# A change to a kernel

A Trainium2 kernel in raw Bass. Each change is traced through the code before it is run; then its result is given, and at the end why.

## The inputs

From the reference program:

~~~python
D_MODEL = 2048
BATCH = 1
SEQ = 256
DEPTH = 2
CTX_LEN = 256
GRID_W = 64
Q_BLOCK = 128
ROPE_THETA = 10000.0
EPS = 1e-6
GQA_HEADS = 8
GQA_KV_HEADS = 2
GQA_GROUP = GQA_HEADS // GQA_KV_HEADS
GQA_HEAD_DIM = 128
GQA_WIDTH = GQA_HEADS * GQA_HEAD_DIM
MLA_HEADS = 8
MLA_NOPE_DIM = 128
MLA_ROPE_DIM = 64
MLA_QK_DIM = MLA_NOPE_DIM + MLA_ROPE_DIM
MLA_V_DIM = 128
MLA_Q_RANK = 512
MLA_KV_RANK = 512
MLA_WIDTH = MLA_HEADS * MLA_V_DIM
D_MIX = GQA_WIDTH + MLA_WIDTH
IN_SIZES = (GQA_WIDTH, GQA_KV_HEADS * GQA_HEAD_DIM, GQA_KV_HEADS * GQA_HEAD_DIM, GQA_WIDTH,
            MLA_Q_RANK, MLA_KV_RANK, MLA_ROPE_DIM, MLA_WIDTH)
D_IN = GQA_WIDTH + 2 * GQA_KV_HEADS * GQA_HEAD_DIM + GQA_WIDTH + MLA_Q_RANK + MLA_KV_RANK + MLA_ROPE_DIM + MLA_WIDTH
DEPTH_2 = 1
CHUNK = 64
Q_BLOCK_2 = 2 * CHUNK
MIX_WIDTH = D_MODEL
ATTN_WIDTH = MIX_WIDTH // 2
ATTN_HEADS = 8
ATTN_HEAD_DIM = ATTN_WIDTH // ATTN_HEADS
LRU_WIDTH = MIX_WIDTH - ATTN_WIDTH
LRU_BLOCKS = 8
CONV_WIDTH = 4
def setup_inputs(seed=0):
    out = dict(first_inputs(seed))
    for name, value in second_inputs(seed + 1).items():
        if name != "x":
            out[name + "_2"] = value
    return out
def setup_inputs(seed=0):
    import zlib
    import numpy as np
    out = dict(_drawn_inputs(seed))
    spreads = {}
    factors = {'b_ada': 5.084,
     'norm_g': 8.0,
     'q_gain': 8.0,
     'k_gain': 8.0,
     'cq_gain': 8.0,
     'ckv_gain': 8.0,
     'conv_b_2': 3.819,
     'lru_b_a_2': 38.438,
     'lru_b_x_2': 8.0,
     'g_attn_out_2': 2.913,
     'g_lru_out_2': 3.094}
    for name, (base, spread) in spreads.items():
        noise = np.random.default_rng([zlib.crc32(name.encode()), seed]).standard_normal(out[name].shape)
        drawn = base * np.exp(spread * noise) if base else spread * noise
        out[name] = __import__('jax').numpy.asarray(drawn.astype(out[name].dtype))
    for name, factor in factors.items():
        out[name] = (out[name] * factor).astype(out[name].dtype)
    return out
~~~

## The kernel

This version passes the check below. Parts that the changes do not touch are left out, as marked.

~~~python
from contextlib import ExitStack
import numpy as np
import concourse.bass as bass
from concourse import mybir
F32 = mybir.dt.float32
F32R = mybir.dt.float32r
U32 = mybir.dt.uint32
ALU = mybir.AluOpType
ACT = mybir.ActivationFunctionType
AX_X = mybir.AxisListType.X
P = 128
D = 2048
DC = D // P
S = 256
T2 = 2 * S
DEPTH = 2
EPS = 1e-6
HEADS = 8
# ... lines 19 to 26 left out
PANEL = TILES * P
GRID_W = 64
THETA = 10000.0
LRU_C = 8.0
TOPK = 16
EARLY = 4
EARLY_STEPS = 2 * TOPK
EARLY_SLOTS = 3
DENSE_SLOTS = 4
PE_ROWS = (1, 3, 5, 9, 11, 13)
QUARTER = TOPK // 4
DOT_SEMS = 8
DVE_ROWS = tuple(j for j in range(TOPK) if j not in PE_ROWS)
# ... lines 40 to 42 left out
CTX, LAT = 0, 1
GQA_SCALE = float(HD) ** -0.5
MLA_SCALE = float(HD + ROPE_D) ** -0.5
COLS = {}
# ... lines 47 to 53 stand in the diff
NCOLS = _n
CONSTS = {}
# ... lines 56 to 60 left out
NCONSTS = _n
ADA = [3 * DC] * DEPTH + [6 * DC]
ADA0 = [0, 3 * DC, 6 * DC]
N_ADA = sum(ADA)
COND = 2 * DC
# ... lines 66 to 71 left out
def make_plan():
    panels = [(0, "ada", i) for i in range(COND)]
    for layer in range(DEPTH):
        first = (("k", 2), ("v", 2), ("kr", 1), ("q", 8)) if layer else (("q", 8), ("k", 2), ("v", 2), ("kr", 1))
        for kind, n in first + (("cq", 4), ("ckv", 4), ("g", 16), ("uqr", 1), ("uqn", 2), ("ukn", 2), ("uv", 2), ("out", DC)):
            panels += [(layer, kind, i) for i in range(n)]
    panels += [(2, "f", 0)] + [(2, "lx", i) for i in range(8)]
    for i in range(HEADS):
        panels += [(2, "q", i)] + [(2, "lru", 0)] * (i == 0) + [(2, "k", i), (2, "v", i)]
    panels += [(2, "ly", i) for i in range(8)]
# ... lines 82 to 88 stand in the diff
        def sb(name, shape, dt=F32):
            return ctx.enter_context(nc.sbuf_tensor(name, shape, dt))
        def sem(name):
            return ctx.enter_context(nc.semaphore(name))
        psum = ctx.enter_context(nc.psum_tensor("psum", [P, 8, 512], F32))
        HL = 0
        HALF = DC * T2
        AR = HL + 2 * HALF
# ... lines 97 to 102 left out
        memr = sb("memr", [P, CACT + 2 * D - AR])
        base_r = nc.sbuf_base - 4 * (CACT + 2 * D)
# ... lines 105 to 110 stand in the diff
            if len(shape) == 2:
                v = v.rearrange("p (a b) -> p a b", a=shape[0])
            if len(shape) == 3:
                v = v.rearrange("p (a b c) -> p a b c", a=shape[0], b=shape[1])
            return v
# ... lines 116 to 152 left out
        consts = sb("consts", [P, NCONSTS])
        bada = sb("bada", [P, N_ADA])
        bf = sb("bf", [P, 1])
        ones = sb("ones", [P, P])
        eps_t = sb("eps_t", [P, 1])
        mod = sb("mod", [P, N_ADA, 2])
        scl = sb("scl", [P, DC, 2])
        junk = sb("junk", [P, D], mybir.dt.bfloat16)
        sq = sb("sq", [P, 3, T2])
# ... lines 162 to 170 left out
        stat = sb("stat", [P, 3, 4])
        def col(name, i=0):
            return cols[:, COLS[name] + i:COLS[name] + i + 1]
        def con(name, w):
            return consts[:, CONSTS[name]:CONSTS[name] + w]
        ident = con("ident", P)
# ... lines 177 to 182 left out
        x_out = sem("x_out")
# ... lines 184 to 204 left out
        evac = {"V": sem("evac_dve"), "A": sem("evac_act")}
        sq_ready = sem("sq_ready")
        sq_used = sem("sq_used")
# ... lines 208 to 234 left out
        idx_ready = sem("idx_ready")
        row_in = [sem(f"row_in{i}") for i in range(15)]
        row_added = sem("row_added")
        row_multiplied = sem("row_multiplied")
# ... lines 239 to 243 left out
        vs_ready = sem("vs_ready")
# ... lines 245 to 251 stand in the diff
        stages = []
        totals = dict(out=0, V=0, A=0, N=0, sq=0, ms=0, swap=0, unit=0, head=0, xn=0, ada=0, xh=0, xl=0, md=0, half=0, gate=0)
# ... lines 254 to 258 left out
        def stage(kind, **kw):
            st = dict(kind=kind, n0=dict(totals), k=len(stages), **kw)
            stages.append(st)
            return st
        def gemm(first, n, make):
# ... lines 264 to 370 left out
        X = region(AR, DC, T2)
        for layer in range(DEPTH):
# ... lines 373 to 495 left out
            first_x["panels"] = summed["ahead"] // 2
            g += DC
# ... lines 498 to 504 stand in the diff
        LXW = S + 3
        lx = region(AR, 8, LXW)
        hs = region(AR, 8, S)
        at = AR + 8 * LXW
# ... lines 509 to 516 left out
        m_hi, m_lo = split_view("m_hi", B, DC, S), split_view("m_lo", B + DC * S, DC, S)
        sq_flat = sq[:, :, :].rearrange("p a b -> p (a b)")
# ... lines 519 to 525 stand in the diff
                   gain=[("final_g", c) for c in range(DC)], streams=[(slice(0, S), LAT)], a=ADA0[2], **halves)])
# ... lines 527 to 537 left out
        mix = gemm(g, 42, in2)
# ... lines 539 to 548 left out
        mixed = stage("mixed", engines=("pe", "act", "dve"))
        mix["groups"] = mixed["groups"] = []
        for first, gain in ((0, "g_attn"), (8, "g_lru")):
# ... lines 552 to 556 left out
        X2, H2 = region(AR, DC, S), region(AR + 4096, DC, S)
# ... lines 558 to 565 left out
        summed["regain"] = [(X2[:, out_chunk(i), :], out_chunk(i)) for i in range(DC)]
        g += DC
# ... lines 568 to 573 stand in the diff
        queries = gemm(g, DC, pqp)
        g += DC
        hx = region(AR + 8192, D)
        add(queries, [dict(turn=[H2[:, 4 * b + j, 0:P] for j in range(4)], eng="VA"[b % 2], act=ACT.Copy,
                           dst=hx[:, 512 * b:512 * b + 512]) for b in range(4)])
# ... lines 579 to 589 left out
        def dense(p, at):
            group, part = divmod(p[2], 4)
            o = dict(x=(l_hi, l_lo), eng="A" if part == 3 else "N", dense=p[2])
            if part == 3:
                by_token = dots.rearrange("(t e) o -> t (e o)", e=N_EXP)
# ... lines 595 to 600 stand in the diff
        st["upto"], st["outs"][0]["after"] = queries["k"], [keys["outs"][-1]]
# ... lines 602 to 609 stand in the diff
                st["next"] = mix["next"] = next(s_ for s_ in stages[st["k"]:] if s_["kind"] == "gemm")
# ... lines 611 to 621 left out
        def begin(eng, me, st):
            upto = st["norm"]["k"] if me == "pe" and "norm" in st else st.get("after", st["k"])
            if "upto" in st and (me == "pe" or me in ("act", "dve") and "choose" in st):
                upto = st["upto"]
            if me in ("act", "dve") and st.get("seam"):
                upto = 0
            if me != "sp" and ("follows" in st or "quad" in st) or me == "pe" and "after_split" in st:
                upto = 0
            for e in ("pe", "act", "dve"):
                if e != me and ended(e, upto):
                    eng.wait_ge(done[e], ended(e, upto))
            n_in = [sum(s["kind"] == "load_x" and s["part"] == i for s in stages[:st["k"]]) for i in range(2)]
            n_out = sum(s["kind"] == "store_x" for s in stages[:st["k"]])
            n_g = sum(s["kind"] == "load_g" for s in stages[:st["k"]])
            for i in range(2):
                if n_in[i] and st["kind"] == "norm" and me in ("dve", "act"):
                    eng.wait_ge(x_in[i], 16 * n_in[i])
            if n_g and me == "dve" and st["kind"] == "attend":
                st["gates_in"] = 16 * n_g
            if n_out and me in ("act", "dve") and st["kind"] == "gemm":
                eng.wait_ge(x_out, 16 * n_out)
        def bank(n):
            return psum[:, n, :]
# ... lines 645 to 677 left out
        def _(sp):
# ... lines 679 to 703 left out
            for st in stages:
                if st["kind"] == "load_x":
# ... lines 706 to 709 left out
                    if nout:
                        sp.wait_ge(x_out, 16 * nout)
# ... lines 712 to 716 left out
                elif st["kind"] == "load_g":
# ... lines 718 to 720 left out
                    for i in sorted(set(gate_slot[:n_gates])):
                        sp.wait_ge(g_out[i], 16 * gate_slot[:n_gates].count(i))
                    sp.dma_start(st["x"], gstore.rearrange("p (c t) -> p c t", c=DC)[:, c0:c1, :]).then_inc(g_in, 16)
                elif st["kind"] == "load_c2":
                    begin(sp, "sp", st)
                    sp.dma_start(cact[:, 0, :], cvec[2:3, :].broadcast_to([P, D])).then_inc(c2_in, 16)
                elif st["kind"] == "store_x":
# ... lines 728 to 738 stand in the diff
                        sp.dma_start(X0[:, 4 * b:4 * b + 4, :], x_all[:, 4 * b:4 * b + 4, :]).then_inc(x0_in[b], 16)
                    for n in range(COND):
                        if n == 4:
                            sp.dma_start(consts[:, :], consts_d).then_inc(const_in, 16)
                            sp.dma_start(bada[:, :], bada_d).then_inc(const_in, 16)
                            sp.dma_start(bf[:, :], bf_d).then_inc(const_in, 16)
                            for i in range(COND, COND + QUAD):
                                sp.dma_start(raw_at(i, PANEL)[:, 0:PANEL // 2], panels[i][:, 0:PANEL // 2]).then_inc(quad_in, 16)
                        if n == 14:
                            for i in range(COND, COND + QUAD):
                                sp.dma_start(raw_at(i, PANEL)[:, PANEL // 2:], panels[i][:, PANEL // 2:]).then_inc(w_in_s[slot_of[i]], 16)
                        if cond_before[n]:
                            sp.wait_ge(cond_used, cond_before[n][-1] + 1)
                        sp.dma_start(region(cond_at[cond_slot[n]], PANEL), panels[n]).then_inc(cond_in[cond_slot[n]], 16)
# ... lines 753 to 779 left out
            sp.wait_ge(x_out, 16 * nout)
        peer_st = next(s for s in stages if s["kind"] == "peer")
        LATE = 2 * HEADS - EARLY
        row_at = dense_at + [CACT] + [WHL + D * i for i in range(4)] + [ADAR, ADAR + D, AR + 8192] + [HL + D * (i + 1) for i in range(3)]
        row_views = [region(at, D) for at in row_at]
        NSLOT = len(row_at)
# ... lines 786 to 789 left out
        idx = region(AR + 10240, 2 * HEADS, TOPK).bitcast(U32)
# ... lines 791 to 801 stand in the diff
            small_at[0] += int(np.prod(shape))
# ... lines 803 to 827 left out
        def _(pool):
# ... lines 829 to 880 left out
            def row(m, j):
                r = m * TOPK + j
                if r >= NSLOT:
                    used, count = row_free(r - NSLOT)
# ... lines 885 to 917 left out
            row(0, 13)
# ... lines 919 to 931 stand in the diff
            if isinstance(n, int):
                return s_[:, n, :]
            return s_[:, bass.ds(n, 1), :].rearrange("p a b -> p (a b)")
        def pe_inside(pe, st, step):
            for gr in st["inside"]:
                for j, at in enumerate(gr.get("sum_at", ())):
# ... lines 938 to 942 left out
                    pe.wait_ge(sq_ready, n + 1)
                    pe.matmul(bank(SUM_BANK)[:, 0:w], ones[:, :], sq[:, n % 2, 0:w], start=j == 0,
                              stop=j == len(gr["x"]) - 1).then_inc(sq_used, 1)
# ... lines 946 to 954 left out
        def pe_gemm(pe, st):
# ... lines 956 to 992 left out
        def pe_dense(pe, st, o):
# ... lines 994 to 996 left out
            if part == 0 and group >= 2:
                pe.wait_ge(evac["A"], st["outs"][o["dense"] - 5]["ev"] + 1)
# ... lines 999 to 1010 left out
                ins.then_inc(out_full if half else half_used, 1)
# ... lines 1012 to 1018 stand in the diff
                    pe.wait_ge(evac[outs[o["n"] - 4]["eng"]], outs[o["n"] - 4]["ev"] + 1)
# ... lines 1020 to 1110 left out
        def pe_stats(pe, gr, first=0, end=None):
# ... lines 1112 to 1255 left out
        def pe_attend(pe, st):
# ... lines 1257 to 1293 left out
            for i in range(len(us) + 3):
# ... lines 1295 to 1297 left out
                    turn(us[i - 2])
# ... lines 1299 to 1346 stand in the diff
        def raw_panel(g):
# ... lines 1348 to 1351 left out
        def paced(st, part, taken, first=None):
# ... lines 1353 to 1561 left out
            def squares(gr):
                if not gr.get("summed"):
                    act_squares(act, gr)
            def root(gr):
                act_root(act, gr, chain)
# ... lines 1567 to 1694 left out
            def taken(o):
                p_ = o["n"] - st["outs"][0]["n"]
                evict(o)
                if p_ == 1:
                    act_forget(act, chain)
                if unit_at(p_ - 1):
                    exps(unit_at(p_ - 1))
                if unit_at(p_ - 2):
                    copy(unit_at(p_ - 2))
                if p_ == gates_done + 2:
                    act.wait_ge(gates_ready, 1)
                    act.activation(lru_e, ga, ACT.Exp)
                    act.activation(lru_t, ga, ACT.Tanh).then_inc(th_ready, 1)
                if p_ == gates_done + 5:
                    act.wait_ge(gates_ready, 3)
                    act.activation(lru_t, lru_t, ACT.Sqrt, scale=-1.0).then_inc(bs_ready, 1)
                if LY0 + 2 <= p_ < LY0 + 5:
                    for c in range(3 * (p_ - LY0 - 2), min(3 * (p_ - LY0 - 1), HEADS)):
                        act_square2(act, 0, c)
                if p_ == LY0 + 5:
                    act_root2(act, 0, chain)
                if p_ >= LY0 + 5:
                    for c in range(3 * (p_ - LY0 - 5), min(3 * (p_ - LY0 - 4), 7)):
                        act_square2(act, 1, c)
                if p_ == LY0 + 6:
                    act_rounded2(act, 0)
                    for i in range(2):
                        act_half(act, st["next"]["outs"][0], i)
# ... lines 1723 to 1732 left out
        CHOICES = {}
# ... lines 1734 to 1737 left out
        def act_early(act, k_):
            n, step = divmod(k_, EARLY_STEPS)
            unit, piece = CHOICES.get(k_, (None, None))
# ... lines 1741 to 1745 left out
        def dve_early(dve, k_, chain):
            n, step = divmod(k_, EARLY_STEPS)
            unit, piece = CHOICES.get(k_, (None, None))
# ... lines 1749 to 1761 left out
        def early_rows_of(dve, n, step):
            r = 2 * TOPK * n + step
            row = early_rows[:, r % EARLY_SLOTS, :]
# ... lines 1765 to 1772 left out
            else:
                j = step - TOPK
                dve.wait_ge(early_used, r)
                if n == 0 and j == 0:
                    dve.tensor_scalar(yacc[:, 0, :], row, coef[:, j:j + 1], None, ALU.mult).then_inc(early_used, 1)
# ... lines 1778 to 1783 stand in the diff
                act.wait_ge(dots_in[p % DOT_SEMS], 16 * QUARTER * (p // DOT_SEMS + 1))
# ... lines 1785 to 1819 stand in the diff
            def chain(ins):
                link[0] += 1
                ins.then_inc(act_link, 1)
                act.wait_ge(act_link, link[0])
# ... lines 1824 to 1827 left out
            for st in stages:
# ... lines 1829 to 1835 stand in the diff
            if a in (2 * DC, ADA0[2]):
                dve.wait_ge(cvec_ready, 1 + (a == ADA0[2]))
# ... lines 1838 to 1844 left out
            dve.tensor_scalar(mod[:, a, ns], mod[:, a, ns], bada[:, a:a + 1], None, ALU.add).then_inc(ada_used, 1)
# ... lines 1846 to 1903 left out
            def taken(o):
                if "regain" in st:
                    if o is st["outs"][0]:
                        regained(0)
                        regained(1)
                    if o["n"] - st["outs"][0]["n"] + 2 < DC:
                        regained(o["n"] - st["outs"][0]["n"] + 2)
                if "step" in o:
                    dve_inside(dve, st, o["step"], chain)
                if o["eng"] == "V":
                    dve.wait_ge(out_full, o["n"] + 1)
                    b = bank(o["bank"])
                    if "resid" in o:
                        if "part" in o:
                            n_in = sum(s_["kind"] == "load_x" and s_["part"] == o["part"] for s_ in stages[:st["k"]])
                            dve.wait_ge(x_in[o["part"]], 16 * n_in)
                        for x, (a0, a1), gate in o["resid"]:
                            ins = dve.scalar_tensor_tensor(x, b[:, a0:a1], gate, x, ALU.mult, ALU.add)
                    else:
                        a0, a1 = out_width(o)
                        src = b[:, a0:a1]
                        if "view" in o:
                            src = src.rearrange(o["view"], d=P, **({"i": 2} if " i " in o["view"] else {}))
                        ins = dve.tensor_copy(o["dst"], src)
                    ins.then_inc(evac["V"], 1)
                p_ = o["n"] - st["outs"][0]["n"]
                if p_ < len(st.get("split", ())):
                    x, hi, lo_, n = st["split"][p_]
                    dve.wait_ge(xh_ready, n + 1)
                    dve.tensor_tensor(lo_, x, hi.bitcast(F32), ALU.subtract)
                if "ropes" in st and p_ in ROPE_TURNS:
                    rotate(dve, st["ropes"][ROPE_TURNS.index(p_)], chain)
                for j in range(o["ada"]):
                    ada_chunk(dve, o["ada0"] + j, chain)
                if "sides" in st and p_ == SIDES_AT:
                    one_side(dve, st["sides"], chain)
# ... lines 1940 to 2033 left out
                dve.tensor_scalar(sv[:, 1:2], sv[:, 0:1], -u["scale"], None, ALU.mult).then_inc(max_ready, 1)
# ... lines 2035 to 2082 left out
            chain(dve.tensor_scalar(lt, cols[:, COLS["lam"]:COLS["lam"] + 8], -1.0, 0.0, ALU.mult, ALU.max))
# ... lines 2084 to 2103 left out
                dve.tensor_tensor(m_lo[:, gr["first"] + c, :], Y[:, gr["first"] + c, :],
                                  m_hi[:, gr["first"] + c, :].bitcast(F32), ALU.subtract).then_inc(xl_ready, 1)
# ... lines 2106 to 2164 left out
            def taken(o):
                p_ = o["n"] - st["outs"][0]["n"]
                if unit_at(p_ - 2):
                    normalise(unit_at(p_ - 2))
                if unit_at(p_ - 1):
                    maximum(unit_at(p_ - 1))
                if p_ == 0:
                    chain(dve.memset(lx[:, :, 0:3], 0.0))
                if p_ == 1:
                    dve_forget_logits(dve, chain)
                if p_ == 3:
                    dve_forget_sums(dve, chain)
                if 2 <= p_ < 10:
                    dve_conv(dve, p_ - 2, chain)
                if p_ + 1 in head_place:
                    forget_columns(head_place[p_ + 1])
                if p_ - 2 in head_place:
                    values_turned(head_place[p_ - 2])
                if p_ - 5 in head_place:
                    take(head_place[p_ - 5])
                recurrence(p_ - gates_done - 2)
                if p_ >= LY0 + 1:
                    dve_gated(dve, p_ - LY0 - 1)
                if p_ == LY0 + 6:
                    scaled, _ = dve_scaled2(dve, 0, chain)
                    for c in range(8):
                        scaled(c)
                    dve_normed2(dve, 0)
                    for i in range(2):
                        dve_half(dve, st["next"]["outs"][0], i)
                if p_ == LY0 + 7:
                    _, remainder = dve_scaled2(dve, 0, chain)
                    for c in range(8):
                        remainder(c)
# ... lines 2199 to 2230 left out
        def choose_experts(dve, n, link):
# ... lines 2232 to 2243 left out
            dve.tensor_copy(eidx[:, n, :], abf[:, 1, :]).then_inc(idx_ready, 1)
# ... lines 2245 to 2247 left out
        sums_dve = psum[:, 4:8, :].rearrange("p b n -> p (b n)")
        sums_pe = psum[:, 0:4, :].rearrange("p b n -> p (b n)")
        def dve_peer(dve, st, chain):
            def coefficients(p):
                m, k = divmod(p, TOPK // QUARTER)
                part = slice(QUARTER * k, QUARTER * k + QUARTER)
# ... lines 2254 to 2265 stand in the diff
                    row, by = row_views[r % NSLOT], late_coefs[:, m, j:j + 1]
# ... lines 2267 to 2273 stand in the diff
                    if p + 1 < 4 * LATE:
                        coefficients(p + 1)
                    if m + 2 < LATE:
                        if p % 4 < 2:
                            choose_keys(dve, EARLY + m + 2, p % 4, chain)
                        if p % 4 == 2:
# ... lines 2280 to 2285 stand in the diff
                    chain(dve.tensor_tensor(yacc[:, t, :], sums_dve, yacc[:, t, :], ALU.add))
# ... lines 2287 to 2315 stand in the diff
            def chain(ins):
                link[0] += 1
                ins.then_inc(dve_link, 1)
                dve.wait_ge(dve_link, link[0])
            dve.memset(ones[:, :], 1.0).then_inc(setup_done, 1)
            dve.memset(eps_t[:, :], EPS).then_inc(setup_done, 1)
# ... lines 2322 to 2325 left out
            for st in stages:
# ... lines 2327 to 2333 stand in the diff
    return w[:, oc * P:oc * P + P].reshape(k // P, P, P).transpose(1, 0, 2)
def _rope_tables(dim):
    rows = S // GRID_W
    row = np.repeat(np.arange(rows, dtype=np.float32), GRID_W)
    col = np.tile(np.arange(GRID_W, dtype=np.float32), rows)
# ... lines 2339 to 2343 left out
    return np.tile(np.concatenate([c, c]), (reps, 1)), np.tile(np.concatenate([-s_, s_]), (reps, 1))
# ... lines 2345 to 2363 left out
def _arrays(i):
# ... lines 2365 to 2369 left out
    panels = []
    for layer in range(DEPTH):
# ... lines 2372 to 2382 left out
        for _, kind, n in [p for p in make_plan() if p[0] == layer]:
# ... lines 2384 to 2398 left out
    for _, kind, n in [p for p in make_plan() if p[0] == 2]:
# ... lines 2400 to 2410 left out
    panels = np.stack([p.reshape(P, PANEL) for p in panels])
    ada = np.concatenate([np.ascontiguousarray(w.T).reshape(-1, P, D) for w in
# ... lines 2413 to 2415 left out
    xin = x.T.reshape(DC, P, T2).transpose(1, 0, 2).reshape(P, DC * T2)
    cvec = np.stack([f["c_ctx"], f["c"][0], f["c_2"][0]])
    cols = np.zeros((P, NCOLS), np.float32)
    for name, a in (("norm_g", f["norm_g"]), ("final_g", f["final_g"]), ("q_gain", f["q_gain"]), ("k_gain", f["k_gain"]), ("cq_gain", f["cq_gain"]),
# ... lines 2420 to 2431 stand in the diff
    nc = _bacc.Bacc("TRN2", target_bir_lowering=False, num_devices=1)
    arrays, args = {}, []
    for name, a in _arrays(inputs).items():
# ... lines 2435 to 2442 stand in the diff
~~~

## The check

Each version is built for the chip and then run in the instruction-level simulator with its race detector on. The run must end, and the outputs must be finite and agree with the reference within bounds. A version can fail by a data race, a semaphore race, a deadlock, NaN or inf, wrong values, a read of memory that it has not written, or a refusal by the build. The simulator fills memory that was never written with NaN and refuses most reads of bytes that still belong to an earlier tile.

## Change 1, to the kernel above

~~~diff
--- before.py
+++ after.py
@@ -47,7 +47,7 @@
 _n = 0
 for _name, _w in (("norm_g", DEPTH * DC), ("final_g", DC), ("q_gain", DEPTH), ("k_gain", DEPTH), ("cq_gain", DEPTH * RC),
                   ("ckv_gain", DEPTH * RC), ("g_mix", DC), ("conv_w", 32), ("conv_b", 8), ("b_a", 8),
-                  ("b_x", 8), ("lam", 8), ("g_attn", 8), ("g_lru", 8), ("g_ffn", DC), ("g_final", DC),
+                  ("b_x", 8), ("lam", 8), ("g_attn", 8), ("g_lru", 8), ("g_ffn", DC),
                   ("cvec", 2 * DC)):
     COLS[_name] = _n
     _n += _w
@@ -82,7 +82,7 @@
     for kind, n in (("out", DC), ("pq", DC), ("pk", 1), ("u", N_EXP // P)):
         panels += [(2, kind, i) for i in range(n)]
     return panels
-def build(nc, panels, ada, xin, cvec, cols_d, consts_d, bada_d, bf_d, peer_u, peer_v, out):
+def build(nc, panels, ada, xin, cvec, cols_d, consts_d, bada_d, bf_d, peer_u, peer_v, gfin_d, out):
     plan = make_plan()
     ctx = ExitStack()
     with ctx:
@@ -105,6 +105,7 @@
         xstore = nc.dram_tensor("xstore", [P, DC * S], F32).ap()
         dots = nc.dram_tensor("dots", [N_EXP * S, 1], F32).ap()
         gstore = nc.dram_tensor("gstore", [P, DC * T2], F32).ap()
+        gate2_d = nc.dram_tensor("gate2_d", [1, D], F32).ap()
         def region(off, *shape):
             n = int(np.prod(shape))
             v = memh[:, off:off + n] if off < AR else memr[:, off - AR:off - AR + n]
@@ -245,7 +246,11 @@
         wexp_ready = sem("wexp_ready")
         gelu_ready = sem("gelu_ready")
         dve_link = sem("dve_link")
-        fin_root, fin_scaled = sem("fin_root"), sem("fin_scaled")
+        gain_in, gate2_out, gate2_in = sem("gain_in"), sem("gate2_out"), sem("gate2_in")
+        x_turned, x_back = sem("x_turned"), sem("x_back")
+        fin_gated, fin_taken, fin_squared = sem("fin_gated"), sem("fin_taken"), sem("fin_squared")
+        fin_gained, fin_root = sem("fin_gained"), sem("fin_root")
+        fin_scaled = {"V": sem("fin_scaled_dve"), "A": sem("fin_scaled_act")}
         act_link = sem("act_link")
         done = {e: sem(f"{e}_stage_done") for e in ("pe", "act", "dve")}
         setup_done = sem("setup_done")
@@ -498,7 +503,7 @@
             if layer == DEPTH - 1:
                 for o in summed["outs"]:
                     o["gained"] = ("final_g", out_chunk(o["n"] - summed["outs"][0]["n"]))
-            stage("store_x", x=X, engines=("sp",))
+            stage("store_x", x=X, gate=layer == DEPTH - 1, engines=("sp",))
         X = X[:, :, S:T2]
         H = region(HL + DC * S, DC, S)
         B = HL + HALF
@@ -519,7 +524,6 @@
         prob2 = [sq_flat[:, S * i:S * i + S] for i in range(2)]
         squares2 = [sq_flat[:, S * i:S * i + S] for i in range(2, 6)]
         rinv2 = probT2[:, 0, :]
-        fin_rinv = sq_flat[:, 0:S]
         halves = dict(hi=[l_hi[:, c, :] for c in range(DC)], lo=[l_lo[:, c, :] for c in range(DC)])
         stage("scale", g="g_mix", gi=0, a=ADA0[2], streams=(LAT,), engines=("dve",), seam=True)
         norm([dict(x=[X[:, c, :] for c in range(DC)], w=D, y=[H[:, c, :] for c in range(DC)], summed=summed, fused=True,
@@ -568,6 +572,7 @@
         stage("scale", g="g_ffn", gi=0, a=ADA0[2] + 3 * DC, streams=(LAT,), engines=("dve",), seam=True)
         norm([dict(x=[X2[:, c, :] for c in range(DC)], w=D, y=[H2[:, c, :] for c in range(DC)],
                    streams=[(slice(0, S), LAT)], a=ADA0[2] + 3 * DC, summed=summed, **halves)])
+        stage("load_gain", engines=("sp",))
         pq = region(B, DC, S)
         def pqp(p, at):
             return [dict(x=(l_hi, l_lo), w=S, eng="A", act=ACT.Copy, dst=pq[:, p[2], :])]
@@ -595,6 +600,10 @@
                 o["store"] = [by_token[P * t:P * t + P, 512 * group:512 * group + 512] for t in range(2)]
             return [o]
         yacc = region(B, 2, D)
+        xrow = region(AR, 2, D)
+        gate_row = region(B + 4096, D)
+        gain_rows = [consts[:, 0:512], consts[:, 512:1024], junk[:, 0:1024].bitcast(F32), junk[:, 1024:2048].bitcast(F32)]
+        gain_halves = [consts[:, 0:1024], junk[:, :].bitcast(F32)]
         st = gemm(g, N_EXP // P, dense)
         st["early"] = True
         st["ahead"], keys["then"], queries["feeds"] = 4, st, st
@@ -602,8 +611,8 @@
         g += N_EXP // P
         assert g == len(plan)
         stage("peer", engines=("pe", "act", "dve"))
-        final = stage("final", engines=("pe", "act", "dve"), sq0=totals["sq"])
-        stage("store_out", x=X2, engines=("sp",))
+        stage("load_gate", engines=("sp",))
+        stage("store_out", engines=("sp",))
         assert totals["ada"] == N_ADA - 2 * DC, totals
         for st in stages:
             if st["kind"] == "mixed":
@@ -728,11 +737,26 @@
                     begin(sp, "sp", st)
                     sp.dma_start(xstore.rearrange("p (c t) -> p c t", c=DC), st["x"][:, :, S:T2]).then_inc(x_out, 16)
                     nout += 1
+                    if st["gate"]:
+                        a = ADA0[2] + 5 * DC
+                        with nc.allow_non_contiguous_dma(reason="one column of the gates becomes a row"):
+                            sp.dma_start(gate2_d.rearrange("o (c p) -> p (o c)", p=P),
+                                         mod[:, a:a + DC, LAT:LAT + 1].rearrange("p a b -> p (a b)")).then_inc(gate2_out, 16)
+                elif st["kind"] == "load_gain":
+                    begin(sp, "sp", st)
+                    for i in range(2):
+                        sp.dma_start(gain_halves[i], gfin_d[0:1, 1024 * i:1024 * i + 1024].broadcast_to([P, 1024])).then_inc(gain_in, 16)
+                elif st["kind"] == "load_gate":
+                    sp.wait_ge(gate2_out, 16)
+                    sp.wait_ge(idx_ready, HEADS)
+                    sp.dma_start(gate_row, gate2_d.broadcast_to([P, D])).then_inc(gate2_in, 16)
                 elif st["kind"] == "store_out":
-                    for c in range(0, DC, 4):
-                        sp.wait_ge(fin_scaled, c + 4)
-                        sp.dma_start(out.rearrange("p (c t) -> p c t", c=DC)[:, c:c + 4, :], st["x"][:, c:c + 4, :]).then_inc(x_out, 16)
-                        nout += 1
+                    sp.wait_ge(fin_scaled["A"], 1)
+                    sp.dma_start(out[0:P, :], yacc[:, 0, :]).then_inc(x_out, 16)
+                    for b, e, n in ((2, "V", 1), (0, "A", 2), (3, "V", 2), (1, "A", 3)):
+                        sp.wait_ge(fin_scaled[e], n)
+                        sp.dma_start(out[P:S, 512 * b:512 * b + 512], yacc[:, 1, 512 * b:512 * b + 512]).then_inc(x_out, 16)
+                    nout += 5
                 elif st["kind"] == "opening":
                     x_all = xin.rearrange("p (c t) -> p c t", c=DC)
                     for b in range(X_PARTS):
@@ -791,11 +815,15 @@
         eidx = region(AR + 10496, 2 * HEADS, TOPK).bitcast(U32)
         early_st = next(s for s in stages if s.get("early"))
         early_rows = region(ADAR, EARLY_SLOTS, D)
+        pe_rows = [PE_ROWS] * (LATE - 1) + [()]
+        dve_rows = [DVE_ROWS] * (LATE - 1) + [tuple(range(TOPK))]
+        pe_before = [len(PE_ROWS) * m for m in range(LATE)]
+        dve_before = [len(DVE_ROWS) * m for m in range(LATE)]
         def row_free(r):
             m, j = divmod(r, TOPK)
-            if j in PE_ROWS:
-                return row_multiplied, m * len(PE_ROWS) + PE_ROWS.index(j) + 1
-            return row_added, m * len(DVE_ROWS) + DVE_ROWS.index(j) + 1
+            if j in pe_rows[m]:
+                return row_multiplied, pe_before[m] + pe_rows[m].index(j) + 1
+            return row_added, dve_before[m] + dve_rows[m].index(j) + 1
         small_at = [AR + 4096]
         def small(*shape, dt=F32):
             v = region(small_at[0], *shape)
@@ -919,13 +947,11 @@
             row(0, 14)
             asked = 3 * QUARTER
             for r in range(NSLOT, TOPK * LATE):
-                for d in range(asked, min(asked + (2 if r < NSLOT + QUARTER else 1), TOPK * LATE)):
+                for d in range(asked, min(asked + (2 if r < NSLOT + QUARTER or 0 <= r - TOPK * (LATE - 1) < QUARTER else 1), TOPK * LATE)):
                     dot(*divmod(d, TOPK))
                     asked += 1
                 row(*divmod(r, TOPK))
         coef_ready = sem("coef_ready")
-        fin_copied, fin_added = sem("fin_copied"), sem("fin_added")
-        fin_turned, fin_taken = sem("fin_turned"), sem("fin_taken")
         tokens = con("token", 2 * HEADS).rearrange("p (n o) -> p n o", o=1)
         one_t = sb("one_t", [P, 1])
         def one_unit(s_, n):
@@ -1012,7 +1038,7 @@
         PAIR_LAG = 4
         def keep_warm(pe, n):
             for _ in range(n):
-                pe.matmul(bank(7)[:, 0:S], ones[:, :], con("cos", S), start=True, stop=True, skip_group_check=True)
+                pe.matmul(bank(7)[:, 0:S], ones[:, :], con("swap2", 2 * P), start=True, stop=True, skip_group_check=True)
         def pe_pair(pe, first, second, chunks):
             for o in (first, second):
                 if o["n"] >= 4:
@@ -1299,48 +1325,31 @@
                 if i >= 3:
                     values(us[i - 3])
         def pe_peer(pe, st):
+            for t in range(2):
+                for c in range(DC):
+                    ins = pe.transpose(bank(4 * t + c // 4)[:, P * (c % 4):P * (c % 4) + P], X2[:, c, P * t:P * t + P], ident)
+            ins.then_inc(x_turned, 1)
+            pe.wait_ge(x_back, 4)
             for m in range(LATE):
                 t, first = (EARLY + m) // HEADS, m in (0, HEADS - EARLY)
                 if first and t:
                     pe.wait_ge(half_summed, t)
-                for i, j in enumerate(PE_ROWS):
-                    r, q = m * TOPK + j, m * len(PE_ROWS) + i
+                for i, j in enumerate(pe_rows[m]):
+                    r, q = m * TOPK + j, pe_before[m] + i
                     pe.wait_ge(diag_ready, q + 1)
                     pe.wait_ge(row_in[r % NSLOT], 16 * (r // NSLOT + 1))
                     for b in range(4):
                         ins = pe.matmul(bank(b), diags[:, q % DIAGS, :], row_views[r % NSLOT][:, 512 * b:512 * b + 512],
                                         start=first and i == 0,
-                                        stop=(EARLY + m) % HEADS == HEADS - 1 and i == len(PE_ROWS) - 1)
+                                        stop=m in (HEADS - EARLY - 1, LATE - 2) and i == len(PE_ROWS) - 1)
                     ins.then_inc(row_multiplied, 1)
-        def pe_final(pe, st):
-            def squares(c):
-                n = st["sq0"] + c
-                pe.wait_ge(sq_ready, n + 1)
-                pe.matmul(bank(4)[:, 0:S], ones[:, :], squares2[n % 4], start=c == 0, stop=c == DC - 1).then_inc(sq_used, 1)
-            for c2 in range(DC // 2):
-                if c2 % 2 == 0:
-                    pe.wait_ge(fin_added, c2 // 2 + 1)
-                if c2 < 4:
-                    pe.wait_ge(fin_copied, c2 + 1)
-                else:
-                    pe.wait_ge(fin_taken, 2 * (c2 - 3))
-                for i in range(2):
-                    for t in range(2):
-                        ins = pe.transpose(bank(c2 % 4)[:, S * i + P * t:S * i + P * t + P],
-                                           yacc[:, t, P * (2 * c2 + i):P * (2 * c2 + i) + P], ident)
-                ins.then_inc(fin_turned, 1)
-                if c2 >= 2:
-                    squares(2 * c2 - 4)
-                    squares(2 * c2 - 3)
-            for c in range(DC - 4, DC):
-                squares(c)
         @block.tensor
         def _(pe):
             pe.wait_ge(setup_done, 3)
             for st in stages:
                 if "pe" in st["engines"]:
                     begin(pe, "pe", st)
-                    {"gemm": pe_mix if "mix" in st else pe_gemm, "mixed": pe_mixed, "norm": pe_norm, "opening": pe_opening, "attend": pe_attend, "peer": pe_peer, "final": pe_final}[st["kind"]](pe, st)
+                    {"gemm": pe_mix if "mix" in st else pe_gemm, "mixed": pe_mixed, "norm": pe_norm, "opening": pe_opening, "attend": pe_attend, "peer": pe_peer}[st["kind"]](pe, st)
                     pe.drain().then_inc(done["pe"], 1)
         lam_t = sb("lam_t", [P, 2, 8])
         fm = sb("fm", [P, S])
@@ -1778,6 +1787,8 @@
                     return
                 dve.scalar_tensor_tensor(yacc[:, 0, :], row, coef[:, j:j + 1], yacc[:, 0, :],
                                          ALU.mult, ALU.add).then_inc(early_used, 1)
+        FIRST_HALF = ((4, 3), (6, 0), (8, 0))
+        SQUARED_AT = 7
         def act_peer(act, st, chain):
             def weigh(p):
                 m, k = divmod(p, TOPK // QUARTER)
@@ -1785,35 +1796,53 @@
                 a = late_act[:, m, QUARTER * k:QUARTER * k + QUARTER]
                 act.activation(a, a, ACT.Gelu_apprx_tanh).then_inc(late_gelu, 1)
                 act.wait_ge(late_coef, p + 1)
-                for i, j in enumerate(PE_ROWS):
+                for i, j in enumerate(pe_rows[m]):
                     if j // QUARTER != k:
                         continue
-                    q = m * len(PE_ROWS) + i
+                    q = pe_before[m] + i
                     if q >= DIAGS:
                         act.wait_ge(row_multiplied, q - DIAGS + 1)
                     act.activation(diags[:, q % DIAGS, :], ident, ACT.Identity,
                                    scale=late_coefs[:, m, j:j + 1]).then_inc(diag_ready, 1)
+            def root(total, t):
+                r = stat[:, 2, t:t + 1]
+                chain(act.activation(r, total, ACT.Ln, bias=eps_t[:, :], scale=1.0 / D))
+                act.activation(r, r, ACT.Exp, scale=-0.5).then_inc(fin_root, 1)
+                act.wait_ge(fin_root, t + 1)
+            act.wait_ge(x_turned, 1)
+            for b in range(4):
+                act.activation(xrow[:, 0, 512 * b:512 * b + 512], bank(b), ACT.Copy).then_inc(x_back, 1)
             weigh(0)
             for m in range(LATE):
                 for k in range(1, 4):
                     weigh(4 * m + k)
+                if m == SQUARED_AT:
+                    act.wait_ge(fin_taken, 1)
+                    act.activation(yacc[:, 0, :], xrow[:, 0, :], ACT.Square, accum_out=stat[:, 1, 0:1]).then_inc(fin_squared, 1)
+                if m + 3 == LATE:
+                    act.preload_act_table_set("natural_log_exp_and_others")
                 if m + 2 < LATE:
                     act_wexp(act, EARLY + m + 2)
+                if m + 3 == LATE:
+                    act.wait_ge(fin_squared, 1)
+                    root(stat[:, 1, 0:1], 0)
                 if m + 1 < LATE:
                     weigh(4 * m + 4)
-        def act_final(act, st, chain):
+                if m + 3 == LATE:
+                    act.wait_ge(fin_gained, 1)
+                    act.activation(yacc[:, 0, :], xrow[:, 0, :], ACT.Copy, scale=stat[:, 2, 0:1]).then_inc(fin_scaled["A"], 1)
+            act.preload_act_table_set("natural_log_exp_and_others")
             for b in range(4):
-                act.activation(yacc[:, 1, 512 * b:512 * b + 512], bank(b), ACT.Copy).then_inc(fin_copied, 1)
-            act.preload_act_table_set("natural_log_exp_and_others")
-            for c in range(DC):
-                n = st["sq0"] + c
-                act.wait_ge(fin_taken, c + 1)
-                if c >= 4:
-                    act.wait_ge(sq_used, n - 3)
-                act.activation(squares2[n % 4], X2[:, c, :], ACT.Square).then_inc(sq_ready, 1)
-            act.wait_ge(sq_used, st["sq0"] + DC)
-            chain(act.activation(fin_rinv, bank(4)[:, 0:S], ACT.Ln, bias=eps_t[:, :], scale=1.0 / D))
-            act.activation(fin_rinv, fin_rinv, ACT.Exp, scale=-0.5).then_inc(fin_root, 1)
+                act.wait_ge(fin_taken, b + 2)
+                act.activation(sq_flat[:, 0:512] if b % 2 else sq_flat[:, 512:1024], xrow[:, 1, 512 * b:512 * b + 512], ACT.Square,
+                               accum_out=stat[:, 0, b:b + 1]).then_inc(fin_squared, 1)
+            act.wait_ge(fin_squared, 5)
+            chain(act.activation(sq_flat[:, 1024:1028], stat[:, 0, 0:4], ACT.Copy, accum_out=stat[:, 1, 1:2]))
+            root(stat[:, 1, 1:2], 1)
+            for b in range(2):
+                act.wait_ge(fin_gained, b + 2)
+                z = yacc[:, 1, 512 * b:512 * b + 512]
+                act.activation(z, z, ACT.Copy, scale=stat[:, 2, 1:2]).then_inc(fin_scaled["A"], 1)
         @block.scalar
         def _(act):
             link = [0]
@@ -1829,7 +1858,7 @@
                 if "act" in st["engines"]:
                     begin(act, "act", st)
                     {"gemm": act_mix if "mix" in st else act_gemm, "mixed": act_mixed, "norm": act_norm, "opening": act_opening, "attend": act_attend,
-                     "peer": act_peer, "final": act_final}[st["kind"]](act, st, chain)
+                     "peer": act_peer}[st["kind"]](act, st, chain)
                     act.drain().then_inc(done["act"], 1)
         def ada_chunk(dve, n, chain):
             a = n + 2 * DC
@@ -2254,12 +2283,31 @@
                 dve.wait_ge(late_gelu, p + 1)
                 dve.tensor_tensor(late_coefs[:, m, part], late_act[:, m, part], wgt[:, EARLY + m, part],
                                   ALU.mult).then_inc(late_coef, 1)
+            def first_half(piece):
+                if piece == 0:
+                    dve.wait_ge(gate2_in, 16)
+                    dve.tensor_tensor(yacc[:, 0, :], yacc[:, 0, :], gate_row, ALU.mult).then_inc(fin_gated, 1)
+                if piece == 1:
+                    dve.wait_ge(x_back, 4)
+                    dve.wait_ge(fin_gated, 1)
+                    dve.tensor_tensor(xrow[:, 0, :], yacc[:, 0, :], xrow[:, 0, :], ALU.add).then_inc(fin_taken, 1)
+                if piece == 2:
+                    dve.wait_ge(gain_in, 32)
+                    dve.wait_ge(fin_squared, 1)
+                    for i in range(2):
+                        x = xrow[:, 0, 1024 * i:1024 * i + 1024]
+                        ins = dve.tensor_tensor(x, x, gain_halves[i], ALU.mult)
+                    ins.then_inc(fin_gained, 1)
+            dve.wait_ge(x_turned, 1)
+            for b in range(4):
+                ins = dve.tensor_copy(xrow[:, 1, 512 * b:512 * b + 512], bank(4 + b))
+            chain(ins)
             coefficients(0)
             for m in range(LATE):
                 t, first = (EARLY + m) // HEADS, m in (0, HEADS - EARLY)
-                for i, j in enumerate(DVE_ROWS):
+                for i, j in enumerate(dve_rows[m]):
                     r = m * TOPK + j
-                    p, place_ = 4 * m + j // QUARTER, [j_ // QUARTER for j_ in DVE_ROWS[:i]].count(j // QUARTER)
+                    p, place_ = 4 * m + j // QUARTER, [j_ // QUARTER for j_ in dve_rows[m][:i]].count(j // QUARTER)
                     if place_ == 0:
                         dve.wait_ge(late_coef, p + 1)
                     dve.wait_ge(row_in[r % NSLOT], 16 * (r // NSLOT + 1))
@@ -2267,7 +2315,7 @@
                     if first and i == 0:
                         dve.tensor_scalar(sums_dve, row, by, None, ALU.mult).then_inc(row_added, 1)
                     else:
-                        dve.wait_ge(row_added, m * len(DVE_ROWS) + i)
+                        dve.wait_ge(row_added, dve_before[m] + i)
                         dve.scalar_tensor_tensor(sums_dve, row, by, sums_dve, ALU.mult, ALU.add).then_inc(row_added, 1)
                     if place_ != 1:
                         continue
@@ -2280,6 +2328,12 @@
                             choose_pairs(dve, EARLY + m + 2, chain)
                         if p % 4 == 3:
                             choose_experts(dve, EARLY + m + 2, chain)
+                    if (m, p % 4) in FIRST_HALF:
+                        first_half(FIRST_HALF.index((m, p % 4)))
+                    if p == 4 * (LATE - 1):
+                        dve.wait_ge(row_added, dve_before[m] + i + 1)
+                        dve.wait_ge(row_multiplied, pe_before[m])
+                        chain(dve.tensor_tensor(sums_dve, sums_dve, sums_pe, ALU.add))
                 if EARLY + m == HEADS - 1:
                     dve.wait_ge(row_added, (m + 1) * len(DVE_ROWS))
                     dve.wait_ge(row_multiplied, (m + 1) * len(PE_ROWS))
@@ -2287,29 +2341,25 @@
                     ins = dve.tensor_tensor(yacc[:, t, :], sums_pe, yacc[:, t, :], ALU.add)
                     ins.then_inc(half_summed, 1)
                     dve.wait_ge(half_summed, 1)
-        def dve_final(dve, st, chain):
-            def added(b):
-                dve.wait_ge(fin_copied, b + 1)
-                y = yacc[:, 1, 512 * b:512 * b + 512]
-                dve.tensor_tensor(y, bank(4 + b), y, ALU.add).then_inc(fin_added, 1)
-            def taken(c2):
-                dve.wait_ge(fin_turned, c2 + 1)
-                for i in range(2):
-                    c = 2 * c2 + i
-                    dve.scalar_tensor_tensor(X2[:, c, :], bank(c2 % 4)[:, S * i:S * i + S],
-                                             mod[:, ADA0[2] + 5 * DC + c, LAT:LAT + 1], X2[:, c, :],
-                                             ALU.mult, ALU.add).then_inc(fin_taken, 1)
-            added(0)
-            added(1)
-            for c2 in range(DC // 2):
-                taken(c2)
-                if c2 in (0, 2):
-                    added(2 + c2 // 2)
-            dve.wait_ge(fin_root, 1)
-            for c in range(DC):
-                dve.wait_ge(fin_taken, c + 1)
-                dve.scalar_tensor_tensor(X2[:, c, :], X2[:, c, :], col("g_final", c), fin_rinv, ALU.mult,
-                                         ALU.mult).then_inc(fin_scaled, 1)
+            z = [yacc[:, 1, 512 * b:512 * b + 512] for b in range(4)]
+            x = [xrow[:, 1, 512 * b:512 * b + 512] for b in range(4)]
+            def gated(b):
+                dve.tensor_tensor(z[b], bank(4 + b), gate_row[:, 512 * b:512 * b + 512], ALU.mult).then_inc(fin_gated, 1)
+            def taken(b):
+                dve.wait_ge(fin_gated, b + 2)
+                dve.tensor_tensor(x[b], z[b], x[b], ALU.add).then_inc(fin_taken, 1)
+            dve.wait_ge(row_added, dve_before[-1] + TOPK)
+            gated(0)
+            for b in range(4):
+                if b < 3:
+                    gated(b + 1)
+                taken(b)
+            for b in range(2):
+                dve.tensor_tensor(z[b], x[b], gain_rows[b], ALU.mult).then_inc(fin_gained, 1)
+            dve.wait_ge(fin_root, 2)
+            for b in range(2, 4):
+                dve.scalar_tensor_tensor(z[b], x[b], stat[:, 2, 1:2], gain_rows[b], ALU.mult,
+                                         ALU.mult).then_inc(fin_scaled["V"], 1)
         @block.vector
         def _(dve):
             link = [0]
@@ -2327,7 +2377,7 @@
                 if "dve" in st["engines"]:
                     begin(dve, "dve", st)
                     {"opening": dve_opening, "scale": dve_scale, "mixed": dve_mixed, "gemm": dve_mix if "mix" in st else dve_gemm, "norm": dve_norm, "attend": dve_attend,
-                     "peer": dve_peer, "final": dve_final}[st["kind"]](dve, st, chain)
+                     "peer": dve_peer}[st["kind"]](dve, st, chain)
                     dve.drain().then_inc(done["dve"], 1)
 def _panel(w, oc):
     k = w.shape[0]
@@ -2420,12 +2470,12 @@
                     ("ckv_gain", f["ckv_gain"]), ("g_mix", f["g_mix_2"]), ("conv_w", f["conv_w_2"][0]),
                     ("conv_b", f["conv_b_2"]), ("b_a", f["lru_b_a_2"]), ("b_x", f["lru_b_x_2"]), ("lam", f["lru_lambda_2"]),
                     ("g_attn", f["g_attn_out_2"]), ("g_lru", f["g_lru_out_2"]), ("g_ffn", f["g_ffn_2"]),
-                    ("g_final", f["g_final_2"]),
                     ("cvec", np.stack([f["c_ctx"].reshape(DC, P), f["c"][0].reshape(DC, P)], axis=1))):
         a = a.reshape(-1, P)
         cols[:, COLS[name]:COLS[name] + len(a)] = a.T
     return dict(panels=panels, ada=ada, xin=xin, cvec=cvec, cols=cols, consts=_consts(), bada=bada,
-                bf=np.tile(f["b_f_2"].reshape(HEADS, 1), (P // HEADS, 1)), peer_u=f["peer_u_2"][0], peer_v=f["peer_v_2"][0])
+                bf=np.tile(f["b_f_2"].reshape(HEADS, 1), (P // HEADS, 1)), peer_u=f["peer_u_2"][0], peer_v=f["peer_v_2"][0],
+                gfin=f["g_final_2"].reshape(1, D))
 def kernel(**inputs):
     import concourse.bacc as _bacc
     from concourse.bass_utils import run_bass_kernel_spmd as _run
@@ -2435,8 +2485,7 @@
         a = np.ascontiguousarray(a)
         arrays[f"in_{name}_dram"] = a
         args.append(nc.dram_tensor(f"in_{name}_dram", a.shape, mybir.dt.from_np(a.dtype), kind="ExternalInput").ap())
-    out = nc.dram_tensor("out_0_dram", (P, DC * S), F32, kind="ExternalOutput").ap()
+    out = nc.dram_tensor("out_0_dram", (S, D), F32, kind="ExternalOutput").ap()
     build(nc, *args, out)
     r = _run(nc, [arrays], core_ids=[0])
-    got = r.results[0]["out_0_dram"].reshape(P, DC, S)
-    return np.ascontiguousarray(got.transpose(2, 1, 0)).reshape(1, S, D)
+    return np.ascontiguousarray(r.results[0]["out_0_dram"]).reshape(1, S, D)
~~~

### Trace

1. Hunks in order.
   - `g_final` leaves `cols`, and `gfin_d` and DRAM `gate2_d` appear.
   - Semaphores are replaced, and `fin_scaled` becomes a pair.
   - `store_x` gains `gate`. `load_gain` and `load_gate` are new stages; `final` goes.
   - New views are `xrow` (AR, 4096 columns), `gate_row` (B+4096), `gain_rows` and `gain_halves` (over `consts` and `junk`).
   - SP gets a gate column store, two gain loads, a gate row load and five output stores.
   - `pe_rows`/`dve_rows` give all 16 rows of the last unit to DVE. Pool asks for dots slightly earlier.
   - `keep_warm` reads `swap2`.
   - PE transposes `X2` into banks 0–7. ACT and DVE copy back, finish token half 0 inside the loop, then half 1.
   - The output is token-major.

2. Sizes. HALF = 16*512 = 8192, so B = HL+8192. `yacc` covers B to B+4096 and `gate_row` B+4096 to B+6144. The row slots at `HL + D * (i + 1)` end at HL+8192, below B. `dense_at` and the holders of B+4096 are left out. SP waits `idx_ready` for 8, which is raised inside the peer stage when unit 7 is chosen (m=1). DVE's `begin` for that stage already waited for PE and ACT to end every earlier stage.

3. Turning the residual. `xrow` and `X2` share AR to AR+4096. Can a copy-back overwrite chunks still to be transposed? PE sets `x_turned` on the 32nd transpose, and both copiers wait for it. The Trainium skill's TensorE page states that matmuls complete in program order, so every read of `X2` is finished.

4. Banks after the transposes. ACT drains banks 0–3 and raises `x_back` to 4, which PE awaits before row 0. DVE drains banks 4–7 itself and chains on the last copy before writing `sums_dve`. ACT and DVE use different banks meanwhile. No bank is shared here.

5. Row counts. `PE_ROWS` has 6 entries and `DVE_ROWS` 10; LATE = 12.
   - m=0: PE q is 0..5, DVE waits 1..9.
   - m=5: `pe_before` = 30, `dve_before` = 50.
   - m=11: `pe_rows` is empty, `dve_before` = 110, final wait 126.
   - PE total is 66, matching `pe_before[11]`. `stop` falls at m=3 and m=10, `start` at m=0 and m=4.
   - `row_free(176)` gives `row_added` 111, the first row of unit 11.

   These counts agree.

6. Can the early finish of half 0 block the loop? DVE does piece 0 at (4,3), piece 1 at (6,0) and piece 2 at (8,0). Every quarter has a second DVE row, so `place_ == 1` occurs. ACT at m=7 waits `fin_taken` 1, already due at (6,0). DVE at (8,0) waits `fin_squared` 1, which ACT issues after `weigh(31)` and before `weigh(32)`. ACT at m=9 waits `fin_gained` 1 from (8,0). `gate2_in` depends on idx 8, reached at m=1. No cycle appears.

7. Values of half 0. After m=3 `yacc[:, 0, :]` takes both sums with `half_summed` awaited. It is gated, added to `xrow`, squared by ACT with `yacc` as scratch, multiplied by the gain after `fin_squared`, then scaled into `yacc` and stored. Each producer has a wait in front of its reader.

8. Semaphore totals for half 1. `fin_gated` goes 1 then 2..5, against waits b+2. `fin_taken` likewise. `fin_squared` goes 1 then 5. `fin_root` ends at 2. `fin_gained` reaches 3. A reaches 3 and V reaches 2, in the order that SP awaits them. Five stores match `nout += 5`. `gain_in` is two DMAs, read only at the full 32.

9. Gains in `consts` and `junk`. `begin(sp, "sp", st)` holds the loads until earlier stages end. Do later readers of columns 0..1023 exist? `ident` and `token` are still read, and their offsets are left out; `keep_warm` has been moved off `cos`. Later code that could write `junk`, for example in the early rows, is also left out. The printed lines decide neither.

10. The gate column. `store_x` of the last layer reads `mod` at ADA0[2]+5*DC. The spread of ada chunks is left out; the printed `taken` of the mix issues none, while the layers' gemms do. SP's `begin` covers whatever ended before that stage. No fault can be shown.

11. Pool. At r=176 the earlier schedule had asked 177 dots, and the new term adds up to four; `TOPK * LATE` clips the range at 192. More lead only.

12. The new sum at p=44 (m=11, j=1): `dve.wait_ge(row_added, dve_before[m] + i + 1)` is 112, and `dve.wait_ge(row_multiplied, pe_before[m])` is 66. Ordering is complete. The operands are then
    `dve.tensor_tensor(sums_dve, sums_dve, sums_pe, ALU.add)`
    with `sums_dve = psum[:, 4:8, :]` and `sums_pe = psum[:, 0:4, :]`. Both tensor inputs lie in PSUM. Is that legal on VectorE? The Trainium skill's PSUM page says that a VectorE instruction may take at most one tensor input from PSUM; with two, trn2 reads the second as zeros without an error.

13. Did the old code need this form? No. `act_final` first copied banks 0–3 into `yacc[:, 1, :]`, and `added` then took `bank(4 + b)` with that SBUF operand. The half-0 sums also pair one PSUM operand with `yacc`. The row update `scalar_tensor_tensor(sums_dve, row, by, sums_dve, ...)` takes its other tensor from SBUF. The new line is the only printed one with two PSUM tensors.

14. Consequence. If `sums_pe` reads as zeros, the 7 units m=4..10 lose six of their sixteen rows each for tokens 128..255: 42 of 128 expert rows vanish from half 1, with finite results. A later `gated(b)` reads only `bank(4 + b)`, so nothing restores the loss. Alternatively the builder could reject the operand pair; the Trainium skill does not say that it does, and its phrase "no error" points to a run.

15. Forecast. Handoffs and counts hold. The certain violation is the two-PSUM add, met on every schedule. By the stated rule it gives finite wrong values in the second token half, with a build refusal as the next likeliest form and a simulator that simply adds both as the way to a pass.

Verdict before the run: it gives wrong values (chance of passing: 36 in 100).

### Result

The version was refused by the build.

~~~text
AssertionError: tensor_tensor: in0 and in1 cannot both be in PSUM; an instruction reads at most one non-scalar input from PSUM (copy one to SBUF first)
  line 2489, in kernel: build(nc, *args, out)
  line 2363, in build: @block.vector
  line 2379, in _: {"opening": dve_opening, "scale": dve_scale, "mixed": dve_mixed, "gemm": dve_mix if "mix" in st else dve_gemm, "norm": dve_norm, "attend": dve_attend,
  line 2336, in dve_peer: chain(dve.tensor_tensor(sums_dve, sums_dve, sums_pe, ALU.add))
~~~

## Trying a fix

Step 12 of the trace already found this fault. The message's `in0` is `sums_dve` and its `in1` is `sums_pe`, both in PSUM, at line 2336 in `dve_peer`. The build enforces the limit, so `sums_pe` needs an SBUF copy first.

~~~diff
--- before.py
+++ after.py
@@ -2334,5 +2334,6 @@
                         dve.wait_ge(row_added, dve_before[m] + i + 1)
                         dve.wait_ge(row_multiplied, pe_before[m])
-                        chain(dve.tensor_tensor(sums_dve, sums_dve, sums_pe, ALU.add))
+                        chain(dve.tensor_copy(row, sums_pe))
+                        chain(dve.tensor_tensor(sums_dve, sums_dve, row, ALU.add))
                 if EARLY + m == HEADS - 1:
                     dve.wait_ge(row_added, (m + 1) * len(DVE_ROWS))
~~~

The add now has one PSUM input. Its scratch is row 177's slot: with 15 `row_in` semaphores, likely `NSLOT` = 15, its next load would be row 192, which does not exist. The waits for 112 and 66 cover the row's reader and the PE sums, and `chain` orders the copy before the add. The build stopped here, so later code, left-out overlays of `consts` and `junk`, and the holders of `gate_row` remain the risk. Chance of passing: 76 in 100.

The patched version failed with a data race.

~~~text
RaceCondition: Single-core race (core 0)
WRITE(sq) without proper synchronization with prior op WRITE(sq) which is Activation instruction #1769, but this WRITE is only synchronized with Activation instructions through #1768.
Prior Instruction I-24421 : ACT Activation wait:S[fin_taken]>=2 out=[dt.float32@sq_set+512:[[1536, 128], [1, 512]], dt.float32@stat_set:[[12, 128], [1, 1]]] in=[dt.float32@memr_set+2048:[[31232, 128], [1, 512]], 0, 1, 0] func=ActivationFunctionType.Square  update:S[fin_squared]++1
Current Instruction I-24425 : ACT Activation wait:S[fin_taken]>=4 out=[dt.float32@sq_set+512:[[1536, 128], [1, 512]], dt.float32@stat_set+2:[[12, 128], [1, 1]]] in=[dt.float32@memr_set+3072:[[31232, 128], [1, 512]], 0, 1, 0] func=ActivationFunctionType.Square  update:S[fin_squared]++1
~~~

### A second try, on top of the first

The build refusal is gone, and a fault that it hid now shows, in the change's new tail of `act_peer`. Both instructions are ACT Squares writing 512 columns at `sq` offset 512. The prior one waits `fin_taken` 2, so b=0; the current one waits 4, so b=2. Even b takes `sq_flat[:, 512:1024]`, odd b takes `sq_flat[:, 0:512]`, and b=3 repeats b=1 alike. `fin_taken` counts DVE adds, so ACT has seen its own work only through #1768 while b=0 is #1769. A repair must make each reuse wait for the Square two turns back. `fin_squared` holds 1 from token half 0, so b=0 brings it to 2 and b=1 to 3; the needed value is b. One wait inside the loop cures both pairs and keeps the scratch.

~~~diff
--- before.py
+++ after.py
@@ -1835,4 +1835,6 @@
             for b in range(4):
                 act.wait_ge(fin_taken, b + 2)
+                if b >= 2:
+                    act.wait_ge(fin_squared, b)
                 act.activation(sq_flat[:, 0:512] if b % 2 else sq_flat[:, 512:1024], xrow[:, 1, 512 * b:512 * b + 512], ACT.Square,
                                accum_out=stat[:, 0, b:b + 1]).then_inc(fin_squared, 1)
~~~

At b=2 ACT waits for 2, which b=0 raised, and at b=3 for 3, which b=1 raised. Both increments come from Squares issued earlier on ACT, so no deadlock can follow, and later increments are ordered after the counted ones. The total of 5 is unchanged. The final Copy uses columns 1024 to 1027, apart from the scratch. Remaining risk: a further race in the tail, or wrong values from left-out readers of the overlaid columns. Chance of passing: 77 in 100.

The patched version passed the check.

The run confirms that both patches together build, pass the race detector and give right values in the simulator; the patched version was not run on a chip. They cure both faults for the check. The SBUF copy rests partly on an inference about the left-out `dense_at`, and the run does not prove each inferred offset. The copy adds a DVE instruction. No printed line reads what the four Squares leave in `sq_flat`, so the new wait satisfies the race detector, and it is not shown that a chip would give wrong values without it. The second try's "must" is too strong: Squares that write to separate bytes would leave no such pair of writes.

## Why change 1 failed

The deciding rule is that an instruction reads at most one non-scalar input from PSUM. It comes from the message, and the Trainium skill's PSUM page gives the same limit for VectorE. Before the change, `act_final` copied banks 0–3 into `yacc[:, 1, :]` first, so `added` had an SBUF operand beside its PSUM one.

The second fault has its own rule: the race detector refuses a second ACT write to the same bytes that no wait or explicit drain orders after the first, and program order on that one engine was not enough for it. The old `act_final` reused its four `squares2` buffers only after `act.wait_ge(sq_used, n - 3)`. The new loop alternates two 512-column parts of `sq_flat` and had only a wait on DVE's progress.

On a chip. The build refuses this version, so no program exists and nothing reaches a chip.

The trace in hindsight. Step 12 found the line and the limit; step 14 turned them into the wrong outcome. It held that the phrase "no error" in the skill's page points to a run. That phrase describes execution and could not favour a run over a refusal made before a program exists.

Both operands are plain slices of the one `psum` tensor, visible when the instruction is built, and the check names a refusal by the build among the ways to fail. Step 15 repeats the mistake by ranking a refusal second.

The arithmetic of step 14 (7 units, 42 of 128 rows) is right but describes an execution that did not take place. The counts in steps 5, 8 and 11 stand on recount. Step 8 counted `fin_squared` but did not ask where the four Squares write, so it missed the reused scratch, and step 15's "Handoffs and counts hold" was too broad.

To carry over. When a change drops a PSUM-to-SBUF copy and adds two accumulators directly, check the memory of both tensor inputs of the new VectorE instruction. If both are PSUM, this builder's `tensor_tensor` refuses them before any wait or value matters. Then check each reused scratch output of ACT too: this race detector wants its second write ordered after the first by a wait or an explicit drain, here even though both writes come from ACT.
